# A change to a kernel

A Trainium2 kernel in raw Bass. Each change is traced through the code before it is run; then its result is given, and at the end why.

## The inputs

From the reference program:

~~~python
D_MODEL = 1024
BATCH = 1
SEQ = 512
DEPTH = 2
N_MIXERS = 2
HEAD_DIM = 128
N_MAIN_HEADS = 12
N_MEM_HEADS = 4
N_MEM = 256
INNER = (N_MAIN_HEADS + N_MEM_HEADS) * HEAD_DIM
MAIN_W = N_MAIN_HEADS * HEAD_DIM
MEM_W = N_MEM_HEADS * HEAD_DIM
RET_KEY_DIM = HEAD_DIM // 2
BLOCK_Q = 128
RET_CHUNK = 128
ROPE_BASE = 10000.0
EPS = 1e-6
NEG = -1e30
FOX_IN = 3 * MAIN_W + N_MAIN_HEADS + MEM_W + INNER
RET_IN = 2 * N_MAIN_HEADS * RET_KEY_DIM + MAIN_W + MEM_W + INNER
N_FOX = len(range(0, DEPTH, N_MIXERS))
N_RET = len(range(1, DEPTH, N_MIXERS))
DEPTH_2 = 1
GRID_W = 64
CTX_LEN = 256
D_HYENA = 512
D_GLA = D_MODEL - D_HYENA
GLA_HEADS = 4
GLA_DK = D_GLA // 2
GLA_DV = D_GLA
GLA_HEAD_DK = GLA_DK // GLA_HEADS
GLA_HEAD_DV = GLA_DV // GLA_HEADS
GATE_RANK = 16
GATE_NORMALIZER = 16.0
GLA_CHUNK = 64
SHORT_CONV = 3
FILTER_EMB = 33
FILTER_BANDS = (FILTER_EMB - 1) // 2
FILTER_HIDDEN = 64
FAST_DECAY_PCT = 0.3
SLOW_DECAY_PCT = 1.5
DECAY_TARGET = 1e-2
D_FF = 4 * D_MODEL
def setup_inputs(seed=0):
    out = dict(first_inputs(seed))
    for name, value in second_inputs(seed + 1).items():
        if name != "x":
            out[name + "_2"] = value
    return out
def setup_inputs(seed=0):
    import zlib
    import numpy as np
    out = dict(_drawn_inputs(seed))
    spreads = {}
    factors = {'mem_norm_g': 8.0,
     'ctx_2': 3.322,
     'c_ctx_2': 4.573,
     'conv_b_2': 4.389,
     'gk_w_fwd_2': 3.048,
     'gk_b_fwd_2': 8.0,
     'gk_w_bwd_2': 4.036,
     'gk_b_bwd_2': 8.0,
     'gla_norm_2': 8.0,
     'norm_mlp_2': 3.795}
    for name, (base, spread) in spreads.items():
        noise = np.random.default_rng([zlib.crc32(name.encode()), seed]).standard_normal(out[name].shape)
        drawn = base * np.exp(spread * noise) if base else spread * noise
        out[name] = __import__('jax').numpy.asarray(drawn.astype(out[name].dtype))
    for name, factor in factors.items():
        out[name] = (out[name] * factor).astype(out[name].dtype)
    return out
~~~

## The kernel

This version passes the check below. Parts that the changes do not touch are left out, as marked.

~~~python
import math
from contextlib import ExitStack
import numpy as np
import concourse.bass as bass
from concourse import mybir
ALU = mybir.AluOpType
ACT = mybir.ActivationFunctionType
AX = mybir.AxisListType
F32 = mybir.dt.float32
F32R = mybir.dt.float32r
BF16 = mybir.dt.bfloat16
U32 = mybir.dt.uint32
# ... lines 13 to 15 left out
T = 512
# ... lines 17 to 20 left out
QSCALE = 1.0 / math.sqrt(128.0)
# ... lines 22 to 101 left out
        self.at, self.complete = {}, False
    def __call__(self, *name):
        return self.at[name] if self.complete else self.at.get(name)
class Signal:
# ... lines 106 to 112 left out
    def also(self, *name):
        self.marks.at[name] = self, self.n
    def last(self):
        return self, self.n
class Engine:
    def __init__(self, eng):
        self.eng, self.seen = eng, {}
    def wait_ge(self, *marks):
        for m in marks:
            if m and self.seen.get(m[0], 0) < m[1]:
                self.seen[m[0]] = m[1]
                self.eng.wait_ge(m[0].sem, m[1])
class Tally:
    def wait_ge(self, *a):
        pass
    def then_inc(self, *a):
        pass
# ... lines 130 to 171 left out
    def unit(self, beside=None):
# ... lines 173 to 182 left out
def build(nc, a, out, stack):
    done = Marks()
# ... lines 185 to 189 left out
    def at(name, shape, kb, dt=F32, extra=0):
        return nc.alloc_sbuf_tensor_at(name, shape, dt, offset=BASE + int(kb * KB) + extra)
    by_pe, by_dve, by_act, by_pool = (signal(n) for n in ("tensor_done", "vector_done", "scalar_done", "gpsimd_done"))
    raw_in = [signal("raw_in%d" % i, 16) for i in range(NRAW)]
    x_in, par_in = [signal("x_in%d" % i, 16) for i in range(4)], signal("par_in", 16)
# ... lines 195 to 200 left out
    psum = stack.enter_context(nc.psum_tensor("banks", [128, 8, 512], F32))
    bank = [psum[:, i, :] for i in range(8)]
# ... lines 203 to 205 left out
    X = at("X", [128, 8, T], 44)
# ... lines 207 to 218 left out
    small = {}
    for n, w in (("eps", 8), ("sc", 8), ("scc", 8), ("mod", 48), ("modc", 16), ("gx", 8), ("gxc", 8), ("gx2", 8), ("gfx", 8),
                 ("mx", 8), ("nmx", 8), ("sum", 8), ("rs", 8), ("cq", 48), ("tq", 16)):
        small[n] = at(n, [128, w], 0, F32, int(o1))
        o1 += 4 * w
# ... lines 224 to 230 stand in the diff
    ada_acc = [at("ada%d" % i, [128, 1024], o) for i, o in enumerate((140, 144, 201.5, 104))]
    C0 = 167.5
    T1, T2 = at("T1", [128, T], C0 + 30), at("T2", [128, T], C0 + 32)
    R = at("R", [128, T], C0 + 38)
    ACC = at("ACC", [128, T], C0 + 24)
    ACC2 = at("ACC2", [128, T], C0 + 22)
# ... lines 237 to 240 left out
    RM = at("RM", [128, 1, 256], C0 + 8)
    Z0 = at("Z0", [128, T], 92, BF16)
    Kt, Qt = at("Kt", [128, 2, T], C0), at("Qt", [128, 2, T], C0 + 4)
    Vt, Zt = at("Vt", [128, 4, 256], C0 + 8), at("Zt", [128, 2, T], C0 + 12)
    Sc, PT = at("Sc", [128, 1280], C0 + 16), at("PT", [128, 1280], C0 + 21)
# ... lines 246 to 251 stand in the diff
    PT2 = [PT, at("PTodd", [128, 1280], 156)]
    QX, KX = at("QX", [128, T], C0 + 6), at("KX", [128, T], C0 + 16)
    QS, KS_ = at("QS", [128, T], C0 + 18), at("KSw", [128, T], C0 + 26)
    DT = [at("D%d" % i, [128, T], C0 + 34 + 2 * i) for i in range(2)]
    SQ = at("SQ", [128, T], C0 + 28)
    COS, SIN = at("COS", [128, T], 144), at("SIN", [128, T], 146)
    UR, US = at("UR", [128, 4, T], C0), at("US", [128, 4, T], C0 + 8)
    FW = at("FW", [128, 3, 128], C0 + 18)
    FO, FH, EN = at("FO", [128, 1024], 156), at("FH", [128, T], 160), at("EN", [128, T], 162)
    FA, FZ, DEL = at("FA", [128, T], C0 + 26), at("FZ", [128, T], C0 + 34), at("DEL", [128, T], C0 + 36)
    A1 = at("A1", [128, T], C0 + 16)
# ... lines 263 to 266 left out
    UK = at("UK", [128, 4, T], C0 + 16)
    X1 = at("X1", [128, 2, T], C0 + 26)
    R2 = at("R2", [128, T], C0 + 20)
    X0 = at("X0", [128, 4, T], 100)
    Y = at("Y", [128, 8, T], C0)
# ... lines 272 to 277 left out
    OG, LG = at("OG", [128, 4, T], C0), at("LG", [128, 2, 4, 256], C0 + 8)
    KC, VC = at("KC", [128, 2, 256], C0 + 16), at("VC", [128, 2, T], C0 + 18)
    LC, GC = at("LC", [128, 2, 2, 256], C0 + 22), at("GC", [128, 256], C0 + 26)
    MS = at("MS", [128, 6, 128], C0 + 34)
    T3 = at("T3", [128, T], C0 + 28)
# ... lines 283 to 289 left out
    KEC = [at("KEC%d" % d, [128, 2, 128], C0 + 28 + d) for d in range(2)]
# ... lines 291 to 300 left out
        o = PAR[name][0] + i
        return par[:, o:o + n]
    def gate_columns(u):
        return wh[:, u % NW, :].rearrange("p (k n) -> p k n", k=8)
    def gate_rows(i):
# ... lines 306 to 311 stand in the diff
    PLACE = {0: (2, 0, 5, 0), 1: (3, 0, 4, 0), 3: (3, 384, 4, 384), 2: (6, 0, 2, 0)}
    OUT_BANKS = ((0, 1), (6, 7), (2, 3), (4, 5))
    HY_BANKS = ((6, 7, 2, 3), (4, 5, 6, 7))
    SP_BANKS = ((2, 3, 4, 5), (6, 7, 0, 1))
    EM_TURN = {("ends", 0, 0): 1, ("ends", 0, 1): 0, ("decays", 0, 0): 1, ("decays", 0, 1): 0,
# ... lines 317 to 322 left out
    def tensor(pe):
        free = {i: () for i in range(8)}
        def mm(dst, w, x, start, stop):
            return pe.eng.matmul(dst, w, x, start=start, stop=stop, skip_group_check=True)
        def turn(dst, x):
            return pe.eng.transpose(dst, x, ident[:, :])
        def fold(acc, g, n, h):
# ... lines 330 to 333 left out
            i.then_inc(*by_pe("ada turned", g, n, h))
# ... lines 335 to 339 left out
        def features(tag, xh, xl, kts, first, last, banks, u, hi=nothing, lo=nothing, by_k=False, hooks=None, kh=0, keep=False):
            w = halves_of(u, 4)
            if by_k:
                for k in range(4):
                    kk = kts[k]
                    for nt in range(2):
                        b, c = banks[nt], slice(128 * nt, 128 * nt + 128)
                        s0 = first and k == 0
                        pe.wait_ge(done("high", u), hi(kk), *(free[b] if s0 else ()))
                        mm(bank[b], w[0][:, k, c], xh[:, kk, :], s0, False)
                        pe.wait_ge(done("low", u))
# ... lines 351 to 358 left out
            for nt in range(0 if by_k else 2):
                b, c = banks[nt], slice(128 * nt, 128 * nt + 128)
                for k in range(4):
                    kk = kts[k]
                    s0 = first and k == 0
                    pe.wait_ge(done("high", u), hi(kk), *(free[b] if s0 else ()))
# ... lines 365 to 369 left out
                pe.wait_ge(done("low", u))
# ... lines 371 to 383 left out
        def tokens(tag, xh, xl, n, kh, banks, u, lo=nothing, keep=False):
            w = halves_of(u, 4)
            for t in range(n):
                b = banks[t // 2]
                o = bank[b][:, 256 * (t % 2):256 * (t % 2) + 256]
                for k in range(4):
# ... lines 390 to 392 left out
                    pe.wait_ge(done("high", u), done("low", u), lo(kk), *(free[b] if s0 else ()))
# ... lines 394 to 402 left out
        def unit_f(tag, banks=(0, 1), hi=nothing, lo=nothing, by_k=0, beside=None, hooks=None):
# ... lines 404 to 434 left out
        def scales(tag, acc, n):
# ... lines 436 to 441 left out
            i.then_inc(*by_pe("sum col", tag))
            free[7] = (done("sum col kept", tag),)
        def mem_keys(l, j, b, beside=None):
            for kh in range(2):
                u = feed.take()
                w = halves_of(u, 4)
                for nt in range(2):
                    o, c = bank[b][:, 256 * nt:256 * nt + 256], slice(128 * nt, 128 * nt + 128)
                    for k in range(4):
                        kk = 4 * kh + k
                        s0 = kh == 0 and k == 0
                        pe.wait_ge(done("high", u), done("h", "mem", kk), *(free[b] if s0 else ()))
# ... lines 454 to 456 left out
                    pe.wait_ge(done("low", u))
# ... lines 458 to 476 left out
        def mem_turn(l, h):
            pe.wait_ge(done("m probs", l, h))
            for j in range(2):
# ... lines 480 to 483 left out
                e.then_inc(*by_pe("m turned", l, h, j))
                free[b] = (done("m pt", l, h, j),)
        def mem_attend(l, h):
            pe.wait_ge(done("kept", ("vm", l, h // 2), 0), *free[5])
            for j in range(2):
                pe.wait_ge(done("m pt", l, h, j))
# ... lines 490 to 525 left out
        e.then_inc(*by_pe("gates turned"))
        free[6] = (done("cq"),)
        def fox_scores(h):
            j = h % 2
            pe.wait_ge(done("q", ("fq", h // 2), j), done("kept", ("fk", h // 2), j))
            for i in (3, 2, 0, 1):
# ... lines 532 to 534 left out
                mm(o, Qt[:, j, 128 * i:128 * i + 128], Kt[:, j, 0:n], i != 0, i != 2).then_inc(*by_pe("f scored", h, i))
            for i in (3, 2, 0, 1):
                free[BK_Q[i]] = (done("f shifted", h, i),)
        def fox_turn(h):
            pe.wait_ge(done("f probs", h))
            for j in (0, 1, 3, 2):
                b, o = BK[j], 0 if j != 3 else 384
                pe.wait_ge(*free[b])
                for i in range(j, 4):
# ... lines 544 to 557 stand in the diff
            unit_f(("fk", p))
            if p:
                fox_turn(2 * p - 1)
            else:
                mem_turn(0, 3)
# ... lines 563 to 568 left out
            unit_t(("fv", p))
# ... lines 570 to 611 left out
        def ret_attend(h):
            b = (5, 7)[h % 2]
            pe.wait_ge(done("v", ("rv", h // 2)), *free[b])
            for j in range(4):
                n = T - 128 * j
                pe.wait_ge(done("r pt", h, j))
# ... lines 618 to 662 left out
        def phases(tag, x_cos, x_sin, ft, banks, which=range(4)):
# ... lines 664 to 675 left out
        free[6] = (done("sum kept", "x2"),)
        pe.wait_ge(done("squared", "x2 gf"), *free[7])
        mm(bank[7], ones[:, :], ACC2[:, :], True, True).then_inc(*by_pe("sum", "x2 gf"))
        free[7] = (done("sum kept", "x2 gf"),)
# ... lines 680 to 688 left out
        free[4] = (done("even sum kept"),)
# ... lines 690 to 711 left out
        free[4] = (done("sum kept", "ctx"),)
# ... lines 713 to 910 left out
        def turn_out(t, half):
            b = END_BANKS[half][t]
            pe.wait_ge(*free[b], *((done("sums read"),) if b == 6 else ()))
# ... lines 914 to 916 left out
            i.then_inc(*by_pe("turned out", t, half))
        pe.wait_ge(*free[6])
        for src, mark, last in ((ACC, done("squared", "x5"), False), (temp("last", "x5"), None, True)):
# ... lines 920 to 927 left out
        i.then_inc(*by_pe("sum col", "x5"))
# ... lines 929 to 932 left out
    def vector(dve):
        eng = dve.eng
        tt, ts = eng.tensor_tensor, eng.tensor_scalar
        now = {"q read": None, "s read": None, "pt read": None, "nmx free": None, "z read": None, "v read": None}
        ada_last, ada_free, silu = {}, {}, []
        def stt(dst, x, s, y, op0, op1):
            return eng.scalar_tensor_tensor(out=dst, in0=x, scalar=s, in1=y, op0=op0, op1=op1)
# ... lines 940 to 946 left out
        def split(i, u):
            if u in DVE_LOW:
                q = u % NW
                dve.wait_ge(done("high", u), done("w free", u - NW) if u >= NW else None)
                tt(wl[:, q, :], raw[:, i % NRAW, :], wh[:, q, :].bitcast(F32), ALU.subtract).then_inc(*by_dve("low", u))
                by_dve.also("raw free", i)
        def ada(i, g, k):
            for n, acc in enumerate(ada_targets(g)):
                c, x = (small["sc"], small["scc"])[n], raw[:, i % NRAW, :]
                if k == 0:
                    dve.wait_ge(done("raw", i), *silu, ada_free.get(acc))
                    ts(ada_acc[acc][:, :], x, c[:, 0:1], None, ALU.mult).then_inc(*by_dve())
                else:
                    dve.wait_ge(done("raw", i), ada_last[acc])
                    stt(ada_acc[acc][:, :], x, c[:, k:k + 1], ada_acc[acc][:, :], ALU.mult, ALU.add).then_inc(*by_dve())
                ada_last[acc] = by_dve.last()
                if k == 7:
                    by_dve.also("ada", g, n)
            by_dve.also("raw free", i)
        def fold(acc, g, n, h):
            dst = (mod, modc)[n][:, 8 * g:8 * g + 8]
            dve.wait_ge(done("ada turned", g, n, h))
            eng.tensor_reduce(dst[:, 4 * h:4 * h + 4], bank[6 + h].rearrange("p (j q) -> p j q", j=4), AX.X,
                              ALU.add).then_inc(*by_dve("ada summed", g, n, h))
            ada_free[acc] = done("ada turned", g, n, h)
            if h:
                dve.wait_ge(by_dve.last())
                tt(dst, dst, P("bada", 8 * g, 8), ALU.add).then_inc(*by_dve("ada done", g, n))
        feed = Feed(split, ada, fold)
        def add_square(tag, k, n, first=False, last=False, acc=ACC, free=None):
            q = turn("square", tag, k)
            dve.wait_ge(done("square", tag, k), free if first else now["acc", tag])
            if first:
                i = eng.tensor_copy(acc[:, 0:n], q[:, 0:n])
            else:
                i = tt(acc[:, 0:n], acc[:, 0:n], q[:, 0:n], ALU.add)
            i.then_inc(*by_dve())
            now["acc", tag] = by_dve.last()
            temp_used("square", tag, k)
            if last:
                by_dve.also("squared", tag)
        def scaled_low(tag, k, src, g, xh, xl):
            dve.wait_ge(done("h", tag, k))
# ... lines 990 to 996 stand in the diff
            dve.wait_ge(done("unit", tag, j), done("scale", rx), now["z read"])
            tt(dst, bank[j], scale[:, :], ALU.mult).then_inc(*by_dve("kept", tag, j))
            dve.wait_ge(done("tanh", tag, j))
            stt(dst, t[:, :], 1.0, dst, ALU.add, ALU.mult).then_inc(*by_dve("gated", tag, j))
            temp_used("gate", tag, j)
        def gate_plain(tag, j, b, dst):
            t = turn("gate", tag, j)
            dve.wait_ge(done("tanh", tag, j), *wide)
            stt(dst, t[:, :], 1.0, bank[b], ALU.add, ALU.mult).then_inc(*by_dve("gated", tag, j))
            by_dve.also("kept", tag, j)
            temp_used("gate", tag, j)
# ... lines 1008 to 1018 stand in the diff
            eng.reciprocal(rs[:, 0:4], sm[:, 0:4]).then_inc(*by_dve("m recip", l, h))
            dve.wait_ge(by_dve.last())
            for i in range(4):
                ts(S4[:, i, :], S4[:, i, :], rs[:, i:i + 1], None, ALU.mult).then_inc(*by_dve())
            by_dve.also("m probs", l, h)
# ... lines 1024 to 1026 left out
        def mem_turn(l, h):
            dve.wait_ge(done("m turned", l, h, 1), now["pt read"])
            eng.tensor_copy(PT[:, T:2 * T], bank[7]).then_inc(*by_dve("m pt", l, h, 1))
        def finish(l, tile, out, gate, gated, b):
# ... lines 1031 to 1033 left out
            stt(t[:, :], bank[b], 0.5, gate, ALU.mult, ALU.mult).then_inc(*by_dve("z used", l, tile))
            now["z read"] = by_dve.last()
            if low_by_dve(l, tile):
                dve.wait_ge(done("h", "o", l, tile), now["z read"])
                tt(OL[:, tile, :], t[:, :], OH[:, tile, :].bitcast(F32), ALU.subtract).then_inc(*by_dve("l", "o", l, tile))
                temp_used("out", l, tile)
        def mem_attend(l, h):
            now["pt read"] = done("m out", l, h)
# ... lines 1042 to 1068 left out
        dve.wait_ge(done("unit", "forget", 0), done("scale", "x0"))
        tt(CT[:, :], bank[4], R[:, :], ALU.mult).then_inc(*by_dve("kept", "forget", 0))
        dve.wait_ge(done("gate abs"))
        ts(CT[:, :], CT[:, :], P("bf"), 0.0, ALU.add, ALU.min).then_inc(*by_dve("gate min"))
# ... lines 1073 to 1075 left out
        for n, d in (("c", small["sc"]), ("cc", small["scc"])):
            dve.wait_ge(done("silu", n))
            ts(d[:, :], d[:, :], 1.0, 0.5, ALU.add, ALU.mult).then_inc(*by_dve())
# ... lines 1079 to 1089 left out
        tt(CB[:, :], CT[:, :], CB[:, :], ALU.subtract).then_inc(*by_dve())
        dve.wait_ge(by_dve.last())
        eng.tensor_tensor_scan(CT[:, :], ones[:, 0:1].to_broadcast([128, T]), CB[:, :], 0.0, ALU.mult,
                               ALU.add).then_inc(*by_dve("gates summed"))
# ... lines 1094 to 1100 left out
        for j in range(2):
            store_q(("qm", 1), j, R, "x0")
# ... lines 1103 to 1109 left out
        for j in range(2):
            gate_in(("zm", 1), j, Zt[:, j, :], R, "x0")
# ... lines 1112 to 1115 left out
        dve.wait_ge(done("gates turned"))
        eng.tensor_copy(cq, bank[6].rearrange("p (i c) -> p i c", i=4)[:, :, 0:12]).then_inc(*by_dve("cq"))
        ts(CT[:, :], CT[:, :], -1.0, None, ALU.mult).then_inc(*by_dve("sums"))
        def fox_begin(h):
            for i in (3, 2, 0, 1):
                b, n = BK_Q[i], 128 * (i + 1)
                s = Sc[:, OFF_S[i]:OFF_S[i] + n]
# ... lines 1123 to 1137 stand in the diff
            dve.wait_ge(done("f exp", h, 1))
            eng.reciprocal(rs[:, 0:4], sm[:, 0:4]).then_inc(*by_dve("f recip", h))
            dve.wait_ge(by_dve.last())
            for i in (3, 2, 0, 1):
                s = Sc[:, OFF_S[i]:OFF_S[i] + 128 * (i + 1)]
                ts(s, s, rs[:, i:i + 1], None, ALU.mult).then_inc(*by_dve())
            by_dve.also("f probs", h)
        def fox_scores(h):
            fox_begin(h)
# ... lines 1147 to 1153 stand in the diff
            finish(0, h, done("f out", h), Zt[:, h % 2, :], done("gated", ("fz", h // 2), h % 2), 5)
        for p in range(6):
            feed.unit()
            for j in range(2):
                dve.wait_ge(done("unit", ("fk", p), j), now["q read"] if p else None)
# ... lines 1159 to 1161 left out
            else:
                mem_turn(0, 3)
                now["s read"] = done("m turned", 0, 3, 1)
            feed.unit()
            for j in range(2):
                store_q(("fq", p), j, R, "x0")
            if p:
                fox_attend(2 * p - 1)
            else:
# ... lines 1171 to 1176 stand in the diff
                gate_in(("fz", p), j, Zt[:, j, :], R, "x0")
            if p == 5:
                fox_end(11)
            fox_attend(2 * p)
            if p < 5:
                fox_scores(2 * p + 1)
        def project_out(l, steps):
            tag = ("x1", "x2")[l]
# ... lines 1185 to 1191 stand in the diff
            def squares(t):
                add_square(tag, t, T, t == 0, t == 7, free=free)
                if l == 1:
                    add_square("x2 gf", t, T, t == 0, t == 7, ACC2)
# ... lines 1196 to 1209 left out
        now["q read"] = None
# ... lines 1211 to 1219 left out
        turned = by_dve.last()
# ... lines 1221 to 1233 left out
        def rotate(p):
            read = done("r scored", p - 1, 2, 1) if p else done("m scored", 1, 3, 3)
            dve.wait_ge(done("unit", ("rqk", p), 1), read, done("m turned", 1, 3, 1))
            ts(KX[:, :], bank[1], 0.125, None, ALU.mult).then_inc(*by_dve("kept", ("rqk", p), 1))
            t = turn("rotate q", p)
            dve.wait_ge(done("kept", ("rqk", p), 0), turned, temp_free("rotate q", p))
# ... lines 1240 to 1243 left out
            dve.wait_ge(m, by_dve.last(), read, done("sum col", "x1"))
            tt(QR[:, :], t[:, :], QS[:, :], ALU.add).then_inc(*by_dve("rq", p))
# ... lines 1246 to 1252 left out
            tt(KR[:, :], t[:, :], KS_[:, :], ALU.add).then_inc(*by_dve("rk", p))
            temp_used("rotate k", p)
        def ret_scores(p):
            def keep(j, odd):
# ... lines 1257 to 1260 left out
                tt(PT2[odd][:, OFF[j]:OFF[j] + n], bank[b][:, o:o + n], DT[odd][:, 0:n],
                   ALU.mult).then_inc(*by_dve("r pt", h, j))
# ... lines 1263 to 1266 left out
        def ret_square(h):
            dve.wait_ge(done("r square", h))
            tt(OL[:, h, :], SQ[:, :], OH[:, h, :].bitcast(F32), ALU.subtract).then_inc(*by_dve("r squared", h))
# ... lines 1270 to 1290 left out
        def filter_layer(l):
            dve.wait_ge(done("layer", l))
            ts(FH[:, :], bank[2], P("fb", l), P("fr"), ALU.add, ALU.mult).then_inc(*by_dve("layer kept", l))
# ... lines 1294 to 1338 left out
        def normed(tag, src, gain, scale, n, bias, xh, xl):
            def low(k):
# ... lines 1341 to 1479 left out
        eng.tensor_copy(kT[:, 1, :], bank[1]).then_inc(*by_dve("kept", ("gk", 0), 1))
# ... lines 1481 to 1608 left out
        def norm_half(ks, kh):
            def low(k):
# ... lines 1611 to 1625 left out
        def square(g, k, t):
# ... lines 1627 to 1629 left out
            if made[0] % 3 == 0:
                dve.wait_ge(done("h", "f", g, k))
                tt(FLO[g % 2][:, k, :], t[:, :], FHI[g % 2][:, k, :].bitcast(F32), ALU.subtract).then_inc(*by_dve("l", "f", g, k))
# ... lines 1633 to 1646 left out
        def down(g):
            for n in range(4):
                feed.unit()
                for j in range(2):
                    t = 2 * n + j
                    dve.wait_ge(done("unit", ("down", g, n), j))
                    if g == 3 and t == 7:
                        for h in range(2):
                            c = slice(256 * h, 256 * h + 256)
                            stt(X[:, t, c], bank[j][:, c], mod[:, 40 + t:41 + t], X[:, t, c], ALU.mult, ALU.add).then_inc(*by_dve("last tile", h))
# ... lines 1657 to 1659 left out
                    stt(X[:, t, :], bank[j], mod[:, 40 + t:41 + t], X[:, t, :], ALU.mult, ALU.add).then_inc(*by_dve("kept", ("down", g, n), j))
# ... lines 1661 to 1668 left out
        eng.reciprocal(col[:, 4:8], col[:, 0:4]).then_inc(*by_dve("root inverse"))
        dve.wait_ge(by_dve.last())
        for half in range(2):
            for t in (1, 3):
                dve.wait_ge(done("turned out", t, half))
                ts(XT[:, t, 512 * half:512 * half + 512], bank[END_BANKS[half][t]], col[:, 4 + t:5 + t], None,
                   ALU.mult).then_inc(*by_dve("final", t, half))
    def scalar(act):
        eng = act.eng
        now = {"s read": None, "sm free": None, "pt read": None, "v read": None, "sq free": None}
        def fn(dst, src, f, **k):
            return eng.activation(dst, src, f, **k)
        def copy(dst, src):
            return eng.activation(dst, src, ACT.Copy)
        def split(i, u):
            act.wait_ge(done("raw", i), done("w free", u - NW) if u >= NW else None)
            if PLAN[i][0] == "g":
                copy(gate_columns(u)[:, :, 0:32], gate_rows(i)).then_inc(*by_act("high", u))
                return
            copy(wh[:, u % NW, :], raw[:, i % NRAW, :]).then_inc(*by_act("high", u))
        feed = Feed(split)
        def scaled_high(tag, k, src, g, xh, *marks):
            act.wait_ge(*marks)
            fn(xh[:, k, :], src[:, k, :], ACT.Copy, scale=g).then_inc(*by_act("h", tag, k))
# ... lines 1693 to 1700 left out
        def scales(tag, n, dst, c, free=None):
            b = bank[6]
            act.wait_ge(done("sum", tag), done("eps"), free)
            fn(dst, b[:, 0:n], ACT.Ln, scale=1.0 / 1024, bias=eps[:, 0:1]).then_inc(*by_act("sum kept", tag))
            m = by_act.last()
            act.wait_ge(done("sum col", tag))
            rc = rcol[:, c:c + n // 128]
            fn(rc, bank[7][:, 0:n // 128], ACT.Ln, scale=1.0 / 1024, bias=eps[:, 0:1]).then_inc(*by_act("sum col kept", tag))
            act.wait_ge(m)
            fn(dst, dst, ACT.Exp, scale=-0.5).then_inc(*by_act("scale", tag))
            act.wait_ge(done("sum col kept", tag))
            fn(rc, rc, ACT.Exp, scale=-0.5).then_inc(*by_act("scale col", tag))
        def rstd(mark, kept, made, b, n, dst, dim, *free):
            act.wait_ge(mark, done("eps"), *free)
            fn(dst, bank[b][:, 0:n], ACT.Ln, scale=1.0 / dim, bias=eps[:, 0:1]).then_inc(*by_act(*kept))
            act.wait_ge(by_act.last())
            fn(dst, dst, ACT.Exp, scale=-0.5).then_inc(*by_act(*made))
        def tanh_kept(tag, j, dst):
            t = temp("gate", tag, j)
            act.wait_ge(done("kept", tag, j), temp_free("gate", tag, j))
            fn(t[:, :], dst, ACT.Tanh, scale=0.5).then_inc(*by_act("tanh", tag, j))
        def tanh_bank(tag, j, b):
            t = temp("gate", tag, j)
# ... lines 1724 to 1733 stand in the diff
            copy(PT[:, 0:T], bank[4]).then_inc(*by_act("m pt", l, h, 0))
            now["s read"] = done("m turned", l, h, 1)
        def finish(l, tile):
            t = temp("out", l, tile)
            act.wait_ge(done("z used", l, tile))
            copy(OH[:, tile, :], t[:, :]).then_inc(*by_act("h", "o", l, tile))
        def mem_attend(l, h):
            now["pt read"] = done("m out", l, h)
            finish(l, 12 + h)
        def mem_values(l, j, b):
            feed.unit()
            act.wait_ge(done("unit", ("vm", l, j), 0), done("scale col", "mem"))
            for t in range(2):
                fn(vm[l][:, t, 256 * j:256 * j + 256], bank[b][:, 256 * t:256 * t + 256], ACT.Copy,
                   scale=rcol[:, t:t + 1]).then_inc(*by_act("kept", ("vm", l, j), 0))
        feed.split_next()
        for k in range(8):
            scaled_high("x0", k, X, P("g0", k), HH, done("x in", k // 2), done("par"))
        feed.split_next()
        feed.take()
        for k in range(8):
            square("x0", k, X[:, k, :], T, done("x in", k // 2))
# ... lines 1756 to 1758 left out
        feed.unit(lambda: scales("x0", T, R[:, :], 2))
# ... lines 1760 to 1762 left out
        fn(CB[:, :], CT[:, :], ACT.Abs, bias=P("bf")).then_inc(*by_act("gate abs"))
        act.wait_ge(by_act.last())
        fn(CB[:, :], CB[:, :], ACT.Exp, scale=-1.0).then_inc(*by_act())
        m = by_act.last()
        for n, d in (("c", small["sc"]), ("cc", small["scc"])):
# ... lines 1768 to 1770 left out
        fn(CB[:, :], CB[:, :], ACT.Ln, bias=one).then_inc(*by_act("gate log"))
# ... lines 1772 to 1788 left out
            tanh_kept(("zm", 1), j, Zt[:, j, :])
        mem_turn(0, 2)
        mem_begin(0, 3)
        mem_values(1, 1, 6)
        mem_attend(0, 2)
# ... lines 1794 to 1807 stand in the diff
        def store_v(tag, rx):
            for t in range(4):
                act.wait_ge(done("unit", tag, t // 2), done("scale col", rx), now["v read"])
                fn(Vt[:, t, :], bank[t // 2][:, 256 * (t % 2):256 * (t % 2) + 256], ACT.Copy,
                   scale=rcol[:, 2 + t:3 + t]).then_inc(*by_act("kept", tag, t // 2))
            by_act.also("v", tag)
        now["v read"] = done("kept", ("km", 1, 1), 0)
        for p in range(6):
# ... lines 1816 to 1820 left out
            feed.unit()
            if p:
                fox_attend(2 * p - 1)
            else:
# ... lines 1825 to 1831 stand in the diff
                tanh_kept(("fz", p), j, Zt[:, j, :])
            fox_attend(2 * p)
            if p < 5:
                fox_begin(2 * p + 1)
        def project_out(l, steps):
            tag = ("x1", "x2")[l]
            def squares(n, j):
                t, m = 2 * n + j, done("kept", ("out", l, n), j)
                square(tag, t, X[:, t, :], T, m, now["pt read"])
                if l == 1:
                    square("x2 gf", t, X[:, t, :], T, m, scale=P("gf", t))
            for n in range(4):
# ... lines 1844 to 1847 left out
                for j in range(2 if l == 0 else 0):
                    scaled_high("x1", 2 * n + j, X, P("g1", 2 * n + j), HH, done("kept", ("out", 0, n), j),
# ... lines 1850 to 1870 left out
        def keep_q(p):
            act.wait_ge(done("unit", ("rqk", p), 0), done("r scored", p - 1, 2, 1) if p else done("m scored", 1, 3, 3),
                        done("rq", p - 1) if p else None)
            copy(QX[:, :], bank[0]).then_inc(*by_act("kept", ("rqk", p), 0))
        def ret_attend(h):
            now["v read"] = now["pt read"] = done("r out", h)
        def ret_square(h):
            act.wait_ge(done("r out", h), now["sq free"])
            fn(SQ[:, :], bank[(5, 7)[h % 2]], ACT.Square).then_inc(*by_act())
            act.wait_ge(by_act.last())
            copy(OH[:, h, :], SQ[:, :]).then_inc(*by_act("r square", h))
# ... lines 1882 to 1910 left out
        def filter_taps(t):
            act.wait_ge(done("del"), done("decayed", t - 1, 1) if t else done("layer", 2))
            fn(FZ[:, :], DEL[:, :], ACT.Exp, scale=P("nt", t)).then_inc(*by_act("window", t))
            for d, y in enumerate((FA, A1)):
                square("taps", (t, d), y[:, :], T, done("taps made", t))
        def filter_norm():
            act.wait_ge(done("energy sum"))
            fn(chs, bank[4][:, 0:4], ACT.Ln, bias=eps[:, 0:1]).then_inc(*by_act("energy kept"))
            act.wait_ge(by_act.last())
            fn(chs, chs, ACT.Exp, scale=-0.5).then_inc(*by_act("energy scale"))
# ... lines 1921 to 2121 left out
        def high(g, k, t):
# ... lines 2123 to 2171 left out
    def gpsimd(pool):
        tt = pool.eng.tensor_tensor
# ... lines 2174 to 2244 left out
        def product(ft):
            for n, op in ((2, ALU.add), (3, ALU.add), (0, ALU.subtract), (1, ALU.subtract)):
                y, a, b = Y[:, 4 * ft + n, :], TM[(tm[0] + 1) % 4][:, :], TM[(tm[0] + 2) % 4][:, :]
                tm[0] += 3
                if n % 2:
                    pool.wait_ge(done("times", ft, n, 1))
                    tt(y, y, a, ALU.add).then_inc(*by_pool("y half", ft, n))
# ... lines 2252 to 2260 left out
        for c in (1, 2):
            t = temp("hyena", c)
            pool.wait_ge(done("h", "y", c), done("hyena", c))
            tt(YL[:, c, :], t[:, :], YH[:, c, :].bitcast(F32), ALU.subtract).then_inc(*by_pool("l", "y", c))
# ... lines 2265 to 2288 left out
        def low(g, k, t):
            made[0] += 1
            if made[0] % 3:
                pool.wait_ge(done("h", "f", g, k), done("f", g, k))
                tt(FLO[g % 2][:, k, :], t[:, :], FHI[g % 2][:, k, :].bitcast(F32), ALU.subtract).then_inc(*by_pool("l", "f", g, k))
# ... lines 2294 to 2311 left out
    def sync(sp):
        dma = sp.eng.dma_start
        def load(i):
            if i < len(PLAN):
                s = i % NRAW
                sp.wait_ge(done("raw free", i - NRAW) if i >= NRAW else None)
                dma(raw[:, s, :], a["wst"][i]).then_inc(*raw_in[s]("raw", i))
# ... lines 2319 to 2322 left out
        dma(par[:, :], a["par"]).then_inc(*par_in("par"))
        load(0)
        for i in range(4):
            dma(X[:, 2 * i:2 * i + 2, :], a["xT"][:, 2 * i:2 * i + 2, :]).then_inc(*x_in[i]("x in", i))
        load(1)
        load(2)
        for i, t in enumerate((ident, onesf, maskf)):
            dma(t[:, :], a["cst"][:, 128 * i:128 * i + 128]).then_inc(*cst_in("consts"))
        for i in range(2):
            dma(MX[:, 4 * i:4 * i + 4, :], a["memT"][:, 4 * i:4 * i + 4, :]).then_inc(*mem_in[i]("mem in", i))
# ... lines 2333 to 2338 left out
        sp.wait_ge(done("sums"))
        dma(sums, CT[0:12, :]).then_inc(*stored("sums kept"))
        def load_c(h):
            if h < 12:
                sp.wait_ge(done("sums kept"), done("f shifted", h - 1, 1) if h else done("gates summed"),
                           done("masked", h - 1) if h else None)
                dma(CB[:, :], sums[h:h + 1, :].to_broadcast([128, T])).then_inc(*cb_in("cb", h))
        load_c(0)
        for p in range(6):
            units(2)
            load_c(2 * p + 1)
            units(1)
            feed.unit((lambda: load_c(12)) if p == 5 else None)
            if p < 5:
# ... lines 2353 to 2358 stand in the diff
        units(4)
        def load_d(h):
            if h < 12:
                sp.wait_ge(done("r pt", h - 2, 2) if h > 1 else done("kept", ("out", 0, 3), 1))
                dma(DT[h % 2][:, :], a["dec"][h]).then_inc(*decay_in[h % 2]("decay", h))
        for h in range(2):
            load_d(h)
        for p in range(6):
            feed.unit()
            sp.wait_ge(done("kept", ("rqk", p), 0), done("m turned", 1, 3, 1), done("rk", p - 1) if p else None)
            for b in range(4):
                o, i = 32 * b, 32 * (b ^ 1)
                dma(QS[o:o + 32, :], QX[i:i + 32, :]).then_inc(*swap_in[0]("q swapped", p))
            sp.wait_ge(done("kept", ("rqk", p), 1))
            for b in range(4):
                o, i = 32 * b, 32 * (b ^ 1)
                dma(KS_[o:o + 32, :], KX[i:i + 32, :]).then_inc(*swap_in[1]("k swapped", p))
# ... lines 2376 to 2379 left out
        sp.wait_ge(done("r pt", 11, 2), done("r scored", 5, 2, 1), done("rk", 5))
        dma(FW[:, :, :], a["fw"]).then_inc(*filter_in("filter"))
        dma(FZ[:, :], a["fz"][:, 0:T]).then_inc(*filter_in("filter"))
        dma(DEL[:, :], a["fz"][:, T:2 * T]).then_inc(*del_in("del"))
        for i in range(16):
            feed.take()
            if i == 1:
                sp.wait_ge(done("r out", 11))
                dma(FO[:, :], a["fo"]).then_inc(*decay_in[0]("fo"))
            if i == 13:
                sp.wait_ge(done("half", ("out", 1, 3), 1, 1))
                dma(FT[:, :, :, :], a["dft"]).then_inc(*dft_in("dft"))
            if i == 14:
                sp.wait_ge(done("half", ("out", 1, 3), 2, 1))
                dma(IT[:, :, :, :], a["idft"]).then_inc(*idft_in("idft"))
        sp.wait_ge(done("unit", ("out", 1, 3), 1))
        dma(CX[:, :, :], a["ctxT"]).then_inc(*cx_in("cx"))
# ... lines 2397 to 2400 left out
        sp.wait_ge(done("inverse", 3), done("normed", "ctx", 7), done("sum", "ctx"))
        dma(GW[:, :, :], a["gkw"]).then_inc(*gk_in("gk"))
        dma(MS[:, :, :], a["masks"]).then_inc(*masks_in("masks in"))
        feed.take()
        units(4)
        sp.wait_ge(done("within", 0, 1, 0), done("within", 0, 1, 1))
        for i in range(2):
            dma(RW[:, i, :], a["wst"][FIRST_UP + i]).then_inc(*rows_in("first rows", i))
# ... lines 2409 to 2412 left out
        for half in range(2):
            for t in range(4):
                sp.wait_ge(done("final", t, half))
                dma(out[:, t, 512 * half:512 * half + 512], XT[:, t, 512 * half:512 * half + 512]).then_inc(*stored("stored"))
        sp.wait_ge(done("stored"))
# ... lines 2418 to 2421 left out
    done.complete = True
# ... lines 2423 to 2475 left out
def layout(x):
# ... lines 2477 to 2516 left out
    def turned(v):
# ... lines 2518 to 2544 left out
~~~

## The check

Each version is built for the chip and then run in the instruction-level simulator with its race detector on. The run must end, and the outputs must be finite and agree with the reference within bounds. A version can fail by a data race, a semaphore race, a deadlock, NaN or inf, wrong values, a read of memory that it has not written, or a refusal by the build. The simulator fills memory that was never written with NaN and refuses most reads of bytes that still belong to an earlier tile.

## Change 1, to the kernel above

~~~diff
--- before.py
+++ after.py
@@ -224,7 +224,7 @@
     assert o1 <= 167.5 * KB, o1
     eps, mod, modc = small["eps"], small["mod"], small["modc"]
     one = eps[:, 1:2]
-    mx, nmx, sm, rs = small["mx"], small["nmx"], small["sum"], small["rs"]
+    nmx, sm, rs = small["nmx"], small["sum"], small["rs"]
     gx, gxc, gx2, gfx = small["gx"], small["gxc"], small["gx2"], small["gfx"]
     rcol, chs, SH, col = small["tq"], small["tq"][:, 0:4], small["rs"], small["tq"]
     cq = small["cq"][:, :].rearrange("p (i h) -> p i h", i=4)
@@ -246,6 +246,8 @@
     S4 = Sc[:, 0:1024].rearrange("p (i m) -> p i m", i=4)
     CB, CT = at("CB", [128, T], C0 + 26), at("CT", [128, T], C0 + 28)
     CM = at("CM", [128, T], C0 + 28)
+    VH, PH = at("VH", [128, 3, 256], C0 + 8, F32R), at("PH", [128, 1280], C0 + 21, F32R)
+    PL, VL = at("PL", [128, 1152], 52, F32R), at("VL", [128, 3, 256], 57, F32R)
     sums = nc.dram_tensor("sums_dram", (12, T), F32, kind="Internal").ap()
     RS = at("RS", [128, T], C0 + 2)
     QR, KR = at("QR", [128, T], C0), at("KR", [128, T], C0 + 4)
@@ -306,6 +308,7 @@
         return raw[:, i % NRAW, :].rearrange("p (k n) -> p k n", k=8)[:, :, 0:32]
     OFF = {0: 0, 1: T, 3: 896, 2: 1024}
     BK = {0: 2, 1: 3, 3: 3, 2: 4}
+    OFF_L = {0: 0, 1: T, 2: 896}
     BK_Q = {3: 2, 2: 3, 0: 3, 1: 4}
     OFF_Q = {3: 0, 2: 0, 0: 384, 1: 0}
     OFF_S = {3: 0, 2: T, 0: 896, 1: 1024}
@@ -544,14 +547,22 @@
                     c = o + 128 * (i - j)
                     e = turn(bank[b][:, c:c + 128], Sc[:, OFF_S[i] + 128 * j:OFF_S[i] + 128 * j + 128])
                 e.then_inc(*by_pe("f turned", h, j))
-                if j != 1:
-                    free[b] = (done("f pt", h, j),)
+                if j != 3:
+                    free[b] = (done("f pl", h, j),)
         def fox_attend(h):
             pe.wait_ge(done("v", ("fv", h // 2)), *free[5])
-            for j in range(4):
+            c = slice(128 * (h % 2), 128 * (h % 2) + 128)
+            for j in range(3):
                 o, n = OFF[j], T - 128 * j
-                pe.wait_ge(done("f pt", h, 3 if j == 1 else j))
-                e = mm(bank[5][:, 128 * j:T], Vt[:, j, 128 * (h % 2):128 * (h % 2) + 128], PT[:, o:o + n], j == 0, j == 3)
+                pe.wait_ge(done("f ph", h, j), done("v low", h // 2))
+                mm(bank[5][:, 128 * j:T], VH[:, j, c], PH[:, o:o + n], j == 0, False)
+                mm(bank[5][:, 128 * j:T], VL[:, j, c], PH[:, o:o + n], False, False)
+            pe.wait_ge(done("f pt", h, 3))
+            mm(bank[5][:, 384:T], Vt[:, 3, c], PT[:, 896:1024], False, False)
+            for j in range(3):
+                o, n = OFF_L[j], T - 128 * j
+                pe.wait_ge(done("f pl", h, j))
+                e = mm(bank[5][:, 128 * j:T], VH[:, j, c], PL[:, o:o + n], False, j == 2)
             e.then_inc(*by_pe("f out", h))
             free[5] = (done("z used", 0, h),)
         for p in range(6):
@@ -990,7 +1001,7 @@
             stt(xl[:, k, :], src[:, k, :], g, xh[:, k, :].bitcast(F32), ALU.mult, ALU.subtract).then_inc(*by_dve("l", tag, k))
         def store_q(tag, j, scale, rx):
             dve.wait_ge(done("unit", tag, j), done("scale", rx), now["q read"])
-            stt(Qt[:, j, :], bank[j], QSCALE, scale[:, :], ALU.mult, ALU.mult).then_inc(*by_dve("q", tag, j))
+            stt(Qt[:, j, :], bank[j], -QSCALE, scale[:, :], ALU.mult, ALU.mult).then_inc(*by_dve("q", tag, j))
             by_dve.also("kept", tag, j)
         def gate_in(tag, j, dst, scale, rx):
             t = turn("gate", tag, j)
@@ -1008,11 +1019,10 @@
         def mem_begin(l, h):
             for i in (1, 3):
                 dve.wait_ge(done("m scored", l, h, i))
-                eng.tensor_reduce(mx[:, i - 1:i + 1], bank[2 + i // 2].rearrange("p (i m) -> p i m", i=2), AX.X,
-                                  ALU.max).then_inc(*by_dve())
+                dve.wait_ge(now["nmx free"])
+                eng.tensor_reduce(nmx[:, i - 1:i + 1], bank[2 + i // 2].rearrange("p (i m) -> p i m", i=2), AX.X,
+                                  ALU.min).then_inc(*by_dve("m least", l, h))
             now["q read"] = done("m scored", l, h, 3)
-            dve.wait_ge(by_dve.last(), now["nmx free"])
-            ts(nmx[:, 0:4], mx[:, 0:4], -1.0, None, ALU.mult).then_inc(*by_dve("m neg", l, h))
             now["nmx free"] = done("m exp", l, h, 3)
         def mem_end(l, h):
             dve.wait_ge(done("m exp", l, h, 3))
@@ -1123,15 +1133,13 @@
                 dve.wait_ge(done("f scored", h, 0 if i == 2 else i), done("cb", h), done("cq"), now["s read"])
                 o = OFF_Q[i]
                 if i:
-                    stt(s[:, 0:n - 128], bank[b][:, o:o + n - 128], cq[:, i, h:h + 1], CB[:, 0:n - 128], ALU.add,
-                        ALU.add).then_inc(*by_dve())
+                    stt(s[:, 0:n - 128], bank[b][:, o:o + n - 128], cq[:, i, h:h + 1], CB[:, 0:n - 128], ALU.subtract,
+                        ALU.subtract).then_inc(*by_dve())
                 dve.wait_ge(done("masked", h))
-                stt(s[:, n - 128:n], bank[b][:, o + n - 128:o + n], cq[:, i, h:h + 1], CM[:, n - 128:n], ALU.add,
-                    ALU.add).then_inc(*by_dve("f shifted", h, i))
-                dve.wait_ge(by_dve.last())
-                eng.tensor_reduce(mx[:, i:i + 1], s, AX.X, ALU.max).then_inc(*by_dve())
+                stt(s[:, n - 128:n], bank[b][:, o + n - 128:o + n], cq[:, i, h:h + 1], CM[:, n - 128:n], ALU.subtract,
+                    ALU.subtract).then_inc(*by_dve("f shifted", h, i))
                 dve.wait_ge(by_dve.last(), now["nmx free"])
-                ts(nmx[:, i:i + 1], mx[:, i:i + 1], -1.0, None, ALU.mult).then_inc(*by_dve("f neg", h, i))
+                eng.tensor_reduce(nmx[:, i:i + 1], s, AX.X, ALU.min).then_inc(*by_dve("f least", h, i))
             now["nmx free"] = done("f exp", h, 1)
             now["q read"] = done("f scored", h, 1)
         def fox_end(h):
@@ -1147,7 +1155,12 @@
             fox_end(h)
         def fox_turn(h):
             dve.wait_ge(done("f turned", h, 3), now["pt read"])
-            eng.tensor_copy(PT[:, T:2 * T], bank[3]).then_inc(*by_dve("f pt", h, 3))
+            eng.tensor_copy(PT[:, 896:1024], bank[3][:, 384:512]).then_inc(*by_dve("f pt", h, 3))
+            for j in range(3):
+                n = T - 128 * j
+                dve.wait_ge(done("f ph", h, j))
+                tt(PL[:, OFF_L[j]:OFF_L[j] + n], bank[BK[j]][:, 0:n], PH[:, OFF[j]:OFF[j] + n].bitcast(F32),
+                   ALU.subtract).then_inc(*by_dve("f pl", h, j))
             now["s read"] = done("f turned", h, 2)
         def fox_attend(h):
             now["pt read"] = done("f out", h)
@@ -1171,6 +1184,11 @@
                 mem_attend(0, 3)
             fox_scores(2 * p)
             feed.unit()
+            for t in range(3):
+                dve.wait_ge(done("v high", p, 3 if t == 2 else t), done("f out", 2 * p - 1) if p else None)
+                stt(VL[:, t, :], bank[t // 2][:, 256 * (t % 2):256 * (t % 2) + 256], rcol[:, 2 + t:3 + t],
+                    VH[:, t, :].bitcast(F32), ALU.mult, ALU.subtract).then_inc(*by_dve("kept", ("fv", p), t // 2))
+            by_dve.also("v low", p)
             fox_turn(2 * p)
             feed.unit((lambda: fox_begin(11)) if p == 5 else None)
             for j in range(2):
@@ -1185,7 +1203,7 @@
             free = done("sum col", ("x0", "x1")[l])
             def add_up(n, j):
                 t = 2 * n + j
-                dve.wait_ge(done("unit", ("out", l, n), j), done("x in", t // 2))
+                dve.wait_ge(done("unit", ("out", l, n), j), done("x again" if t > 3 else "x in", t // 2))
                 tt(X[:, t, :], X[:, t, :], bank[j], ALU.add).then_inc(*by_dve("kept", ("out", l, n), j))
                 if l == 0:
                     scaled_low("x1", t, X, P("g1", t), HH, HL)
@@ -1724,10 +1742,10 @@
             act.wait_ge(done("unit", tag, j), temp_free("gate", tag, j))
             fn(t[:, :], bank[b], ACT.Tanh, scale=0.5).then_inc(*by_act("tanh", tag, j))
         def mem_begin(l, h):
-            act.wait_ge(done("m neg", l, h), now["s read"], now["sm free"])
+            act.wait_ge(done("m least", l, h), now["s read"], now["sm free"])
             for i in range(4):
                 fn(S4[:, i, :], bank[2 + i // 2][:, 256 * (i % 2):256 * (i % 2) + 256], ACT.Exp, bias=nmx[:, i:i + 1],
-                   accum_out=sm[:, i:i + 1]).then_inc(*by_act("m exp", l, h, i))
+                   scale=-1.0, accum_out=sm[:, i:i + 1]).then_inc(*by_act("m exp", l, h, i))
             now["sm free"] = done("m recip", l, h)
         def mem_turn(l, h):
             act.wait_ge(done("m turned", l, h, 0), now["pt read"])
@@ -1794,14 +1812,16 @@
         def fox_begin(h):
             for i in (3, 2, 0, 1):
                 s = Sc[:, OFF_S[i]:OFF_S[i] + 128 * (i + 1)]
-                act.wait_ge(done("f neg", h, i), now["sm free"])
-                fn(s, s, ACT.Exp, bias=nmx[:, i:i + 1], accum_out=sm[:, i:i + 1]).then_inc(*by_act("f exp", h, i))
+                act.wait_ge(done("f least", h, i), now["sm free"])
+                fn(s, s, ACT.Exp, bias=nmx[:, i:i + 1], scale=-1.0, accum_out=sm[:, i:i + 1]).then_inc(*by_act("f exp", h, i))
             now["sm free"] = done("f recip", h)
         def fox_turn(h):
             act.wait_ge(done("f turned", h, 0), now["pt read"])
-            copy(PT[:, 0:T], bank[2]).then_inc(*by_act("f pt", h, 0))
+            copy(PH[:, 0:T], bank[2]).then_inc(*by_act("f ph", h, 0))
+            act.wait_ge(done("f turned", h, 3))
+            copy(PH[:, T:896], bank[3][:, 0:384]).then_inc(*by_act("f ph", h, 1))
             act.wait_ge(done("f turned", h, 2))
-            copy(PT[:, 1024:1280], bank[4][:, 0:256]).then_inc(*by_act("f pt", h, 2))
+            copy(PH[:, 1024:1280], bank[4][:, 0:256]).then_inc(*by_act("f ph", h, 2))
         def fox_attend(h):
             now["pt read"] = now["v read"] = done("f out", h)
             finish(0, h)
@@ -1825,7 +1845,11 @@
                 mem_attend(0, 3)
             fox_begin(2 * p)
             feed.unit()
-            store_v(("fv", p), "x0")
+            for t in range(4):
+                act.wait_ge(done("unit", ("fv", p), t // 2), done("scale col", "x0"), now["v read"])
+                fn((VH if t < 3 else Vt)[:, t, :], bank[t // 2][:, 256 * (t % 2):256 * (t % 2) + 256], ACT.Copy,
+                   scale=rcol[:, 2 + t:3 + t]).then_inc(*by_act("v high", p, t))
+            by_act.also("v", ("fv", p))
             fox_turn(2 * p)
             feed.unit((lambda: fox_begin(11)) if p == 5 else None)
             for j in range(2):
@@ -2353,6 +2377,10 @@
                 load_c(2 * p + 2)
         for n in range(16):
             feed.take()
+            if n == 1:
+                sp.wait_ge(done("f out", 11))
+                for i in (2, 3):
+                    dma(X[:, 2 * i:2 * i + 2, :], a["xT"][:, 2 * i:2 * i + 2, :]).then_inc(*x_in[i]("x again", i))
         sp.wait_ge(done("unit", ("out", 0, 3), 1))
         dma(COS[:, :], a["rot"][:, 0:T]).then_inc(*rot_in("rotation"))
         dma(SIN[:, :], a["rot"][:, T:2 * T]).then_inc(*rot_in("rotation"))
~~~

### Trace

1. Hunks in order.
- `mx` is dropped from the unpacking.
- New F32R tensors: `VH` over `Vt` (C0+8), `PH` over `PT` (C0+21), `PL` at 52 KiB, `VL` at 57 KiB.
- `OFF_L` is new.
- PE `fox_turn`: `free[b]` becomes "f pl". PE `fox_attend`: ten matmuls into bank 5.
- `store_q` uses `-QSCALE`.
- DVE `mem_begin`, `fox_begin`: min straight into `nmx`, subtracts, marks "m least", "f least".
- DVE `fox_turn`: copies `bank[3][:, 384:512]`, makes `PL` from banks 2, 3, 4.
- DVE makes `VL` from banks 0, 1.
- `add_up` waits "x again" for t > 3.
- ACT: `scale=-1.0`, `PH` copies from banks 2, 3, 4, `VH`/`Vt` copies from banks 0, 1.
- SP reloads `X[:, 4:8]` on `x_in[2]`, `x_in[3]`.

2. Signs. With `Qt` negated, the bank holds -S. `(bank - cq) - CB` is -(S+cq+CB) = s'. Its min is -max. Exp computes exp(-s' + min s') = exp(s - max), the old value. A large negative mask in `CM` becomes large positive and exponentiates to 0. The memory heads follow the same algebra. How layer 1 makes its memory queries is in left-out lines.

3. "m least" is set twice per (l, h), at i=1 and i=3. `marks.at[name]` keeps the later count, so ACT waits for both reduces. `now["nmx free"]` precedes each reduce, which covers the earlier Exp reads of `nmx`. In `fox_begin` the reduce waits `by_dve.last()` for `s`. Nothing is open here.

4. Placement. `X` is [128,8,512] fp32 from 44 KiB, 2 KiB per tile, to 60 KiB; tiles 4..7 occupy 52..60. `PL` is 1152×4 = 4608 B, 52..56.5. `VL` is 3×256×4 = 3072 B, 57..60. `OFF_L` ranges are 0:512, 512:896, 896:1152, an exact fit. Both overwrite tiles 4..7 only, which the reload restores. `VH` covers `Vt[:, 0:3]`; `Vt[:, 3]` lies 3 KiB on, outside it.

5. Are earlier readers of `X[:, 4:8]` done before the first `VL` write (p=0)? ACT reads `X` in `scaled_high("x0")` and `square("x0")`, whose `by_act` counts are lower than "v high", which DVE waits for. `scaled_high` waited "x in", so the first DMA is ordered too. DVE's own x0 reads feed the matmuls behind "unit", which ACT awaited before "v high". The chain closes it.

6. The reload. SP waits "f out" 11, the mark on the last `PL` matmul. The Trainium skill (TensorE: Matmul & The Clock Gate) states that matmuls end in program order, so all PE reads of `PL` and `VL` are done; DVE's writes precede through "f pl" and "v low". `x_in[2]` goes 16 → 32, with the first increment long awaited. `add_up` t=4,5 waits ("x again",2), t=6,7 ("x again",3). For l=1 the marks are already met. `feed.take()` at n=0,1 is issued before the wait, and "f out" 11 needs no output-projection weights in the printed lines, so no cycle shows.

7. Banks 0 and 1 under `VL`. ACT reads bank 0 at t=0 and t=1, bank 1 at t=2 and t=3, back to back once "unit" is met. DVE runs:
- t=0: waits ("v high", p, 0), reads `bank[0][:, 0:256]`.
- t=1: waits ("v high", p, 1), reads `bank[0][:, 256:512]`.
- t=2: waits ("v high", p, 3), reads `bank[1][:, 0:256]` after both ACT reads of bank 1.
Is DVE's t=0 read ordered against ACT's t=1 read of `bank[0][:, 256:512]`? DVE has seen only ACT's t=0 count. ACT t=1 waits "unit" 0, "scale col" and "v read", none from this DVE instruction. At p=0 the second wait is `None`; at p=3 and p=5 it is "f out" 2p-1, a PE mark that precedes both. So the two reads of bank 0, all 128 partitions, can overlap. The Trainium skill (PSUM — Partial Sum Buffer) states that two different engines on one bank × quadrant collide, a ScalarE read with a VectorE read included, even on disjoint columns. The author's `3 if t == 2` guards bank 1 and leaves bank 0 unguarded. The overlap is also the natural schedule: ACT starts t=1 as t=0 completes, the same event that releases DVE.

8. Bank 3 in `fox_turn`. PE turns j=1 into columns 0:384 and j=3 into 384:512. ACT waits ("f turned", h, 3) and reads `bank[3][:, 0:384]`. DVE waits the same mark and reads `bank[3][:, 384:512]`. Does anything separate them? DVE's copy has no wait on ("f ph", h, 1); that wait comes two instructions later. ACT does not wait on "f pt". ACT's bank 2 copy precedes its bank 3 copy, a delay and no order. Before the change bank 3 had DVE as sole reader here. This is a second unordered pair on one bank, for h=0 through 11.

9. The `PL` reads. j=0, 1, 2 wait ("f ph", h, j) before reading banks 2, 3, 4, so each follows ACT's read of that bank. Inputs are one PSUM and one SBUF tensor, which is legal. `free[2]`, `free[3]`, `free[4]` become "f pl" 0, 1, 2; count ("f pl", h, 1) is above "f pt", so bank 3 is released after all its readers. At j=3, PE waits `free[3]` = ("f pl", h, 1) of the same h? The loop sets `free[b]` after j=1 with `j != 3` true, and j=3 has b=3, so `pe.wait_ge(*free[b])` waits ("f pl", h, 1).

10. That wait needs following. Old code skipped j=1 (`if j != 1`), so j=3 met the old, satisfied mark. New code: PE before j=3 waits ("f pl", h, 1). DVE's `fox_turn` opens with a wait on ("f turned", h, 3), and "f pl" 1 also needs ("f ph", h, 1), for which ACT waits ("f turned", h, 3). PE increments "f turned" 3 only after passing that wait. PE waits on DVE, DVE and ACT wait on PE: a closed cycle at h=0, on every schedule. Step 8's pair is therefore never reached, and step 9's release order is moot.

11. Order in time at p=0. PE runs `unit_t(("fv", 0))`, then `fox_turn(0)`; at p=0 the earlier turn is `mem_turn(0, 3)`. DVE's `VL` loop and ACT's `VH` loop stand before their `fox_turn(2 * p)`. So the bank 0 pair of step 7 executes before the cycle is met. DVE t=0 needs only ("v high",0,0), so it runs.

12. Remaining: `VH` writes wait `now["v read"]`, `PH` and `PL` writes `now["pt read"]`. `free[0]` against "kept" ("fv", p) is set in left-out lines; the mark moves to DVE, whose t=1, t=2 counts follow ACT's reads. Bank 5 has one `start`, at j=0, covering all 512 columns.

13. Weighing. The deadlock of step 10 is certain on every schedule. The bank 0 pair comes earlier in time, but it is two reads of disjoint columns that collide only if they overlap, and the Trainium skill does not say whether the simulator reports it. If reported, the run would stop there as a bank conflict. The certain fault ranks first: the run is expected to hang at `fox_turn(0)`, with PE waiting ("f pl", 0, 1).

Verdict before the run: it deadlocks (chance of passing: 2 in 100).

### Result

The version failed with a data race.

~~~text
PsumBankConflict: PSUM bank conflict (core 0): DVE READ(banks) and the earlier Activation READ(banks) both use PSUM bank 0, partitions 0-31, and nothing orders them: the earlier instruction is Activation instruction #112 and engine DVE is only synchronized with Activation instructions through #111.
Prior Instruction I-11568 : ACT Activation out=[dt.float32r@VH_105_set+256:[[768, 128], [1, 256]]] in=[dt.float32@banks_set+256:[[4096, 128], [1, 256]], 0, dt.float32@tq_79_set+3:[[16, 128], [1, 1]], 0] func=ActivationFunctionType.Copy  update:S[scalar_done]++1
Current Instruction I-9209 : DVE TensorScalarPtr wait:S[scalar_done]>=111 out=[dt.float32r@VL_108_set:[[768, 128], [1, 256]]] in=[dt.float32@banks_set:[[4096, 128], [1, 256]], dt.float32@tq_79_set+2:[[16, 128], [1, 1]], dt.float32@VH_105_set:[[768, 128], [1, 256]]] op0=AluOpType.mult reverse0=False op1=AluOpType.subtract reverse1=False apply_transpose=False is_tensor_scalar_addr=False is_scalar_tensor_tensor=True is_tensor_tensor_scan=False negate_second_output=False  update:S[vector_done]++1
~~~

## Trying a fix

Step 7 found this: the DVE read for `VL` at t=0 waits scalar_done 111, while Activation instruction #112, ACT's t=1 copy, also reads bank 0. DVE needs ("v high", p, 1). Steps 8 and 10 name two more faults, bank 3's pair and the `free[3]` cycle, mended too.

~~~diff
--- before.py
+++ after.py
@@ -548,6 +548,6 @@
                     e = turn(bank[b][:, c:c + 128], Sc[:, OFF_S[i] + 128 * j:OFF_S[i] + 128 * j + 128])
                 e.then_inc(*by_pe("f turned", h, j))
-                if j != 3:
-                    free[b] = (done("f pl", h, j),)
+                if j != 1:
+                    free[b] = (done("f pl", h, 1 if j == 3 else j),)
         def fox_attend(h):
             pe.wait_ge(done("v", ("fv", h // 2)), *free[5])
@@ -1155,5 +1155,5 @@
             fox_end(h)
         def fox_turn(h):
-            dve.wait_ge(done("f turned", h, 3), now["pt read"])
+            dve.wait_ge(done("f turned", h, 3), done("f ph", h, 1), now["pt read"])
             eng.tensor_copy(PT[:, 896:1024], bank[3][:, 384:512]).then_inc(*by_dve("f pt", h, 3))
             for j in range(3):
@@ -1186,5 +1186,5 @@
             feed.unit()
             for t in range(3):
-                dve.wait_ge(done("v high", p, 3 if t == 2 else t), done("f out", 2 * p - 1) if p else None)
+                dve.wait_ge(done("v high", p, 3 if t == 2 else 1), done("f out", 2 * p - 1) if p else None)
                 stt(VL[:, t, :], bank[t // 2][:, 256 * (t % 2):256 * (t % 2) + 256], rcol[:, 2 + t:3 + t],
                     VH[:, t, :].bitcast(F32), ALU.mult, ALU.subtract).then_inc(*by_dve("kept", ("fv", p), t // 2))
~~~

DVE now reads bank 0 after both ACT reads, and bank 3 after ("f ph", h, 1). PE turns j=3 without waiting for its own head's ("f pl", h, 1), yet the next writer of bank 3 does wait for it. ACT's copies wait on no DVE mark of `fox_turn`, so the new waits close no cycle. The risk left lies in left-out readers of `X[:, 4:8]` and in the bank release of the ("fv", p) unit, which likely uses the "kept" marks. Chance of passing: 82 in 100.

The patched version passed the check.

The run confirms a pass of the check; the patched version was not run on a chip. The patch cures the fault: DVE enters banks 0 and 3 after ACT's reads there. It gives up the overlap of DVE's first `VL` read with ACT's t=1 copy, which one bank does not allow. For bank 3, an ACT wait on ("f pt", h, 3) before its copy, in place of DVE's new wait, could also give an order. No run tested the hunks for bank 3 and `free[3]` alone. The forecast's remark on the release of the ("fv", p) banks is a guess at left-out lines.

## Why change 1 failed

Rule: two different engines that access one PSUM bank in the same 32-partition quadrant need an order between them, read against read included. The PSUM page that step 7 names says that such pairs collide even on disjoint columns, with status 1004 and mostly wrong read data, so on a chip the fault is real whenever the two reads overlap. Before the change, `store_v` on ACT was the only printed reader of these banks for the ("fv", p) units.

The trace in hindsight. Step 7 found the exact pair; step 13 misranked it. It set the pair aside because "it is two reads of disjoint columns that collide only if they overlap", treating the report as dependent on the schedule. The message gives as its ground that "nothing orders them", so missing order is enough. Step 7 had shown that missing order, and step 11 had shown that the pair executes before `fox_turn(0)`. Both together give a data race; certainty of a later deadlock cannot outrank an unordered pair met first.

Step 5 rests on left-out lines where it says that DVE's own x0 reads feed the matmuls behind "unit", and it does not say so. The cycle of step 10 and the bank 3 pair of step 8 follow from the code, but no run met either: the failing run stopped earlier, and the patched version has neither.

To carry over. When a change gives a PSUM bank a second reading engine, check that each of its accesses is ordered, before or after, against every access of the other engine to the same bank and quadrant, whichever columns the two touch. An unordered pair of that kind that executes before a later deadlock is the failure met first.
